# A change to a kernel

A Trainium2 kernel in raw Bass. Each change is traced through the code before it is run; then its result is given, and at the end why.

## The inputs

From the reference program:

~~~python
D_MODEL = 1024
BATCH = 1
SEQ = 512
DEPTH = 2
N_MIXERS = 2
S5_GROUP = 16
S5_GROUPS = D_MODEL // S5_GROUP
S5_STATE = 64
N_HEADS = 16
HEAD_DIM = D_MODEL // N_HEADS
IDX_HEADS = 8
IDX_DIM = 64
TOPK_MAX = 256
Q_BLOCK = 128
ROPE_THETA = 10000.0
D_FF = ((8 * D_MODEL // 3 + 255) // 256) * 256
N_S5 = (DEPTH + 1) // 2
N_DSA = DEPTH // 2
DSA_PROJ = 3 * D_MODEL + IDX_HEADS * IDX_DIM + IDX_DIM + IDX_HEADS
EPS = 1e-6
DEPTH_2 = 1
HEAD_DIM_2 = 64
MEM_LEN = 256
NORM_EPS = 1e-6
NEG = -1e30
SCALE = HEAD_DIM_2 ** -0.5
A_HEADS = 4
A_CONFIGS = ((128, 1), (512, 4), (2048, 16))
B_HEADS = 4
SB_BLOCK = 128
C_HEADS = 4
C_KV_HEADS = 2
C_WINDOW = 128
D_HEADS = 4
MOBA_BLOCK = 256
MOBA_TOPK = 3
MOBA_QCHUNK = 16
BAND_BLOCK = 128
REL_BUCKETS = 32
REL_MAX_DIST = 2048
A_BIAS_LO = 0
C_BIAS_LO = A_HEADS
D_BIAS_LO = A_HEADS + C_HEADS
REL_HEADS = A_HEADS + C_HEADS + D_HEADS
X_HEADS = 4
X_HEAD_DIM = 64
X_W = X_HEADS * X_HEAD_DIM
X_SCALE = X_HEAD_DIM ** -0.5
def setup_inputs(seed=0):
    out = dict(first_inputs(seed))
    for name, value in second_inputs(seed + 1).items():
        if name != "x":
            out[name + "_2"] = value
    return out
def setup_inputs(seed=0):
    import zlib
    import numpy as np
    out = dict(_drawn_inputs(seed))
    spreads = {}
    factors = {'s5_lambda_re': 8.0,
     'dsa_q_norm': 8.0,
     'dsa_k_norm': 8.0,
     'g_mix_2': 3.471,
     'g_group_2': 4.552,
     'sinks_2': 8.0,
     'g_cross_2': 8.0,
     'g_mem_2': 8.0,
     'g_mlp_2': 4.118,
     'g_final_2': 2.745}
    for name, (base, spread) in spreads.items():
        noise = np.random.default_rng([zlib.crc32(name.encode()), seed]).standard_normal(out[name].shape)
        drawn = base * np.exp(spread * noise) if base else spread * noise
        out[name] = jnp.asarray(drawn.astype(out[name].dtype))
    for name, factor in factors.items():
        out[name] = (out[name] * factor).astype(out[name].dtype)
    return out
~~~

## The kernel

This version passes the check below. Parts that the changes do not touch are left out, as marked.

~~~python
from contextlib import ExitStack
import numpy as np
import concourse.bass as bass
from concourse import mybir
F32 = mybir.dt.float32
F32R = mybir.dt.float32r
I32 = mybir.dt.int32
ALU = mybir.AluOpType
ACT = mybir.ActivationFunctionType
AX = mybir.AxisListType
P = 128
S = 512
# ... lines 13 to 15 left out
EPS = 1e-6
NEG = -1e30
G, GH, GP = 64, 16, 64
CH = P // GH
# ... lines 20 to 26 stand in the diff
TOPK = min(256, S // 4)
ROUNDS = TOPK // 8
DSA_W = 3 * D + NI * HD + HD + NI
FF = 2816
FT = FF // P
# ... lines 32 to 35 left out
NREL = 12
BUCKETS = 32
BIAS_W = S + P - 1
SLOT = 2048
GAINS = ["norm_mix0", "norm_mix1", "norm_ffn0", "norm_ffn1", "g_mix", "g_cross", "g_mem", "g_mlp", "g_group"]
def shape_constants():
    f = np.float32
    row, col = np.arange(P)[:, None], np.arange(P)[None, :]
    masks = np.stack([np.where(col <= row, 0, NEG), col >= row, col < row], 1).astype(f)
# ... lines 45 to 47 left out
    rope = np.stack([np.concatenate([cos, cos], 1), np.concatenate([-sin, sin], 1)])
    rope = np.ascontiguousarray(rope.reshape(2, TB, P, HD).transpose(2, 0, 1, 3))
# ... lines 50 to 54 left out
    basis = np.zeros((BUCKETS + 3, BIAS_W), f)
    basis[bucket, np.arange(BIAS_W)] = 1
    basis[BUCKETS] = np.where(times > 0, np.log(np.maximum(times, 1)), NEG)
    basis[BUCKETS + 1] = np.where((dist >= 0) & (dist < 128), 0, NEG)
    basis[BUCKETS + 2] = np.where(dist >= 0, 0, NEG)
# ... lines 60 to 67 stand in the diff
FFN_SLOT = [8, 61]
FFN_DOWN = [4, 4, 4, 4, 4, 2]
DSA_SLOT = 42
WO_SLOT = 57
# ... lines 72 to 76 left out
MLP_SLOT = [115, 131]
SLOTS = 147
FFN_TILE, HIN_TILE, MEM_TILE, XQ_TILE, MLP_TILE = [0, 22], 44, 52, 53, [54, 62]
GLU_PANEL, FFN_PANEL, DSA_PANEL, WO_PANEL, HIN_PANEL = 0, [4, 16], 6, 14, 18
MEM_PANEL, HOUT_PANEL, XO_PANEL, MLP_PANEL = 20, 21, 23, [25, 27]
FFN_HID, MLP_HID = [0, 22], [44, 52]
def program(nc, w, out):
    with ExitStack() as ctx:
        def sem(name):
            return ctx.enter_context(nc.semaphore(name))
# ... lines 87 to 92 left out
        w_hi = fixed("w_hi", [P, 2, SLOT], F32R)
        w_lo = fixed("w_lo", [P, 2, SLOT], F32R)
        arena = fixed("arena", [P, 2 * FT * S])
        spare = fixed("spare", [P, 3072])
        ident = fixed("ident", [P, P])
        masks = fixed("masks", [P, 3, P])
        sign = fixed("sign", [P, 1])
# ... lines 100 to 114 left out
        rope = fixed("rope", [P, 2, TB, HD])
        rope_q = fixed("rope_q", [P, 2, TB, HD])
        rope_k = fixed("rope_k", [P, 2, TB, HD])
# ... lines 118 to 124 left out
        PS = ctx.enter_context(nc.psum_tensor("PS", [P, 8, 512], F32))
        KB = 1024
# ... lines 127 to 129 left out
        def place(name, where, at, shape, dt=F32):
            return nc.alloc_sbuf_tensor_at(name, shape, dt, offset=region_at[where] + at)
# ... lines 132 to 134 left out
        tab_c = place("tab_c", "arena", 32 * KB, [P, G, NC])
        tab_s = place("tab_s", "arena", 48 * KB, [P, G, NC])
        b_n = place("b_n", "arena", 64 * KB, [P, G, GH])
        b_s = place("b_s", "arena", 68 * KB, [P, G, GH])
# ... lines 139 to 145 stand in the diff
        pw_is = place("pw_is", "spare", 6912, [P, G, CH + 1])
        uT = place("uT", "x_hi", 0, [P, G, NC])
        nat_b = place("nat_b", "x_lo", 0, [G, 3, GP, GH])
        nat_c = place("nat_c", "x_hi", 0, [P, NB, 3, GP])
# ... lines 150 to 170 stand in the diff
        glu_v = place("glu_v", "spare", 2 * KB, [P, 2, 256])
# ... lines 172 to 177 stand in the diff
        tmp_a = place("tmp_a", "x_res", 4 * KB, [P, GB, CH + 1, GH])
        diag = place("diag", "rope_q", 0, [P, TB, P])
        x_out = place("x_out", "x_lo", 0, [P, TB, D])
        hT_hi = place("hT_hi", "arena", 0, [P, FT, S], F32R)
# ... lines 182 to 213 left out
        basis = place("basis", "spare", 0, [BUCKETS + 3, BIAS_W])
        table = place("table", "spare", 3 * KB, [BUCKETS + 3, NREL])
# ... lines 216 to 226 left out
        w_raw = [sem("w_raw0"), sem("w_raw1")]
        w_rounded, w_split, w_used = sem("w_rounded"), sem("w_split"), sem("w_used")
        t_free, t_first = sem("t_free"), sem("t_first")
        n_free, n_ready = sem("n_free"), sem("n_ready")
        hid_act, hid_hi, hid_done = sem("hid_act"), sem("hid_hi"), sem("hid_done")
        row_sq, row_rstd, row_mean, row_norm = sem("row_sq"), sem("row_rstd"), sem("row_mean"), sem("row_norm")
        turned, x_hi_done, x_lo_done = sem("turned"), sem("x_hi_done"), sem("x_lo_done")
        glu_sig, glu_done = sem("glu_sig"), sem("glu_done")
# ... lines 235 to 250 stand in the diff
            sem("head_sq_done"), sem("head_sum"), sem("head_rstd"), sem("head_norm"), sem("head_sin"), sem("head_cos"), sem("head_done"))
        head_t, head_t_sb = sem("head_t"), sem("head_t_sb")
        ki_squared = sem("ki_squared")
        ki_sq, ki_rs, ki_done, ki_t, ki_t_sb = sem("ki_sq"), sem("ki_rs"), sem("ki_done"), sem("ki_t"), sem("ki_t_sb")
        idx_dot, idx_relu, idx_sum, idx_chosen = sem("idx_dot"), sem("idx_relu"), sem("idx_sum"), sem("idx_chosen")
        q_padded, at_dot, at_logit, at_max, at_prob, at_turn, at_turn_sb, at_pv, at_inv, at_out = (
            sem("q_padded"), sem("at_dot"), sem("at_logit"), sem("at_max"), sem("at_prob"), sem("at_turn"),
            sem("at_turn_sb"), sem("at_pv"), sem("at_inv"), sem("at_out"))
        ld_bias, bias_row, bias_row_sb, bias_out, ld_bias_t = (
            sem("ld_bias"), sem("bias_row"), sem("bias_row_sb"), sem("bias_out"), sem("ld_bias_t"))
        grp_sq, grp_rstd, grp_norm = sem("grp_sq"), sem("grp_rstd"), sem("grp_norm")
        ld_mem, mem_sq, mem_rstd, mem_norm, ld_last = sem("ld_mem"), sem("mem_sq"), sem("mem_rstd"), sem("mem_norm"), sem("ld_last")
        gains_t, gains_sb = sem("gains_t"), sem("gains_sb")
# ... lines 264 to 300 left out
        def _(sp):
# ... lines 302 to 423 left out
            sp.dma_start(g_last[:, :], w["g_final_2"].rearrange("(a d) -> a d", a=1).broadcast_to([P, D])).then_inc(ld_last, 16)
# ... lines 425 to 444 left out
        def _(pool):
            steps = [0]
            def link(ins):
                ins.then_inc(p_step, 1)
                steps[0] += 1
                pool.wait_ge(p_step, steps[0])
# ... lines 451 to 453 left out
            pool.memset(one[:, :], 1.0).then_inc(const_set, 1)
            pool.wait_ge(ld_const, 16 * 2)
            for half in range(2):
                link(pool.tensor_scalar(half_mask[:, half:half + 1], sign[:, :], 1.0 - 2 * half, 0.0, ALU.mult, ALU.max))
# ... lines 458 to 539 stand in the diff
            def split_run(g0, n):
                for g in range(g0, g0 + n):
                    if g < SLOTS:
                        split_rest(g, g % 2)
            def norm_rstd(n):
# ... lines 545 to 551 stand in the diff
            def ffn_split(layer):
                g0 = FFN_SLOT[layer] + 2
                with pool.Fori(0, FT // 2) as i:
# ... lines 555 to 566 left out
            def head_cosine(e, table, tb):
# ... lines 568 to 573 left out
                pool.tensor_tensor(head_c[:, e % 2, :].rearrange("p (h d) -> p h d", d=HD),
                                   head_n[:, e % 3, :].rearrange("p (h d) -> p h d", d=HD),
                                   table[:, 0, tb, :].unsqueeze(1).broadcast_to([P, 8, HD]), ALU.mult).then_inc(head_cos, 1)
# ... lines 577 to 655 left out
                split_run(g0 + MT // 2, MT // 2)
            norm_rstd(6)
        @block.scalar
# ... lines 659 to 664 stand in the diff
            def link(ins):
                ins.then_inc(a_step, 1)
                steps[0] += 1
                act.wait_ge(a_step, steps[0])
            def square(first, last):
                act.wait_ge(ld_x, 16)
                for s in range(first, last):
                    if s >= 1:
                        act.wait_ge(s5_sq, s)
                    act.activation(junk[:, :], xp[:, s, :], ACT.Square, accum_out=ssq[0:NC, s:s + 1]).then_inc(s5_sq, 1)
            act.wait_ge(s5_nat, 1)
            act.activation(small[:, 1:3, :].rearrange("p a g -> p (a g)"), PS[:, 0, 0:2 * G], ACT.Copy).then_inc(s5_nat_sb, 1)
            act.wait_ge(s5_nat, 2)
            act.activation(b_n[:, :, :].rearrange("p g h -> p h g"),
                           PS[:, 1:3, :].rearrange("p b (h g) -> p (b h) g", g=G), ACT.Copy).then_inc(s5_nat_sb, 1)
            act.wait_ge(s5_nat, 3)
            act.activation(b_s[:, :, :].rearrange("p g h -> p h g"),
                           PS[:, 3:5, :].rearrange("p b (h g) -> p (b h) g", g=G), ACT.Copy).then_inc(s5_nat_sb, 1)
            act.wait_ge(s5_ang, 1)
            act.activation(small[:, 12, :], small[:, 11, :], ACT.Sin).then_inc(s5_sin, 1)
            act.activation(small[:, 13, :], small[:, 11, :], ACT.Sin, scale=0.5).then_inc(s5_sin, 1)
            square(0, CH)
            act.dma_start(masks[:, :, :], w["c_masks"]).then_inc(ld_late, 16)
# ... lines 688 to 690 left out
                act.dma_start(gain_rows[row:row + n, :], w[name].rearrange("a (k p) -> (a k) p", p=P)).then_inc(ld_late, 16)
                row += n
            act.dma_start(rope[:, :, :, :], w["c_rope"]).then_inc(ld_qk, 16)
# ... lines 694 to 699 stand in the diff
            act.activation(c_s[:, 0:G // 2, :].rearrange("p g h -> p (g h)"), PS[:, 7, :], ACT.Copy).then_inc(s5_nat_sb, 1)
            act.wait_ge(s5_nat, 6)
            act.activation(c_s[:, G // 2:G, :].rearrange("p g h -> p (g h)"), PS[:, 1, :], ACT.Copy).then_inc(s5_nat_sb, 1)
            act.wait_ge(gains_t, 1)
            act.activation(gains[:, :], PS[:, 0, 0:len(GAINS) * KT], ACT.Copy).then_inc(gains_sb, 1)
            act.wait_ge(s5_rstd, 1)
            for s in range(CH):
                act.activation(u[:, :, s, :], xp[:, s, :].rearrange("p (g h) -> p g h", h=GH), ACT.Copy,
                               scale=rstd[0:NC, s:s + 1]).then_inc(s5_u, 1)
            def gelu(b):
                act.wait_ge(s5_y, b + 1)
                act.activation(y[:, b, :, :].rearrange("p t (g h) -> p g t h", h=GH),
                               PS[0:NC, 6:8, :].rearrange("p b (g t h) -> p (b g) t h", t=CH, h=GH), ACT.Gelu_apprx_tanh).then_inc(s5_gelu, 1)
            def decay_out(b):
# ... lines 714 to 742 stand in the diff
                    o, i = dst[:, k, 0:width], PS[:, k % banks, 0:width]
                    if view:
                        o, i = view(o, i)
                    act.activation(o, i, ACT.Copy, scale=1.0 if gain is None else gains[:, gain * KT + k:gain * KT + k + 1]).then_inc(x_hi_done, 1)
            def round_slot(g, par, use):
# ... lines 748 to 750 left out
                act.activation(w_hi[:, par, :], raw[:, par, :], ACT.Copy).then_inc(w_rounded, 1)
# ... lines 752 to 756 left out
            act.wait_ge(s5_v, NB)
# ... lines 758 to 775 left out
            def norm_sq(n, sem_x, value):
                for tb in range(TB):
# ... lines 778 to 780 left out
                    act.activation(sq_junk[:, :], x_res[:, tb, :], ACT.Square, accum_out=ssq[:, tb:tb + 1]).then_inc(row_sq, 1)
# ... lines 782 to 784 left out
            def ffn_act(layer):
                g0, t0, h0 = FFN_SLOT[layer], FFN_TILE[layer], FFN_HID[layer]
# ... lines 787 to 965 left out
            for part in range(MLP_PARTS):
                g0, t0, h0 = MLP_SLOT[part], MLP_TILE[part], MLP_HID[part]
# ... lines 968 to 980 left out
        def _(dve):
            steps = [0]
            def link(ins):
                ins.then_inc(v_step, 1)
                steps[0] += 1
                dve.wait_ge(v_step, steps[0])
            def pt(i):
                return small[:, i, :]
            tt, ts, stt = dve.tensor_tensor, dve.tensor_scalar, dve.scalar_tensor_tensor
            dve.wait_ge(const_set, 1)
# ... lines 991 to 1006 left out
            dve.wait_ge(s5_nat_sb, 1)
# ... lines 1008 to 1012 left out
            link(dve.tensor_copy(pt(6), pt(5).bitcast(I32)))
            link(stt(pt(9), pt(6), -6.28125, pt(9), ALU.mult, ALU.add))
            link(stt(pt(9), pt(6), -1.9353071795864769e-3, pt(9), ALU.mult, ALU.add))
            ts(pt(11), pt(9), 3.1415925, -3.1415925, ALU.min, ALU.max).then_inc(s5_ang, 1)
# ... lines 1017 to 1023 stand in the diff
            link(dve.memset(pw_i[:, :, 0], 0.0))
            link(tt(pt(4), pt(8), pt(8), ALU.mult))
            link(tt(pt(4), pt(4), pt(4), ALU.mult))
            link(tt(r8[:, :], pt(4), pt(4), ALU.mult))
# ... lines 1028 to 1033 left out
            link(tt(pt(16), pw_i[:, :, 1], pt(2), ALU.mult))
            link(tt(pt(15), pt(15), pt(16), ALU.add))
            link(tt(pt(15), pt(15), pt(4), ALU.mult))
            link(tt(pt(16), pw_i[:, :, 1], pt(1), ALU.mult))
# ... lines 1038 to 1057 stand in the diff
                link(tt(s1, x_r, y_i, ALU.mult))
                link(tt(s2, x_i, y_r, ALU.mult))
                link(tt(o_i, s1, s2, ALU.add))
            for lo, n, e in ((1, 1, 1), (1, 2, 2), (1, 4, 4)):
                cmul(pw_r[:, :, lo + e:lo + e + n], pw_i[:, :, lo + e:lo + e + n],
# ... lines 1063 to 1099 stand in the diff
                o = out_a[b % 3]
                gs = slice(GB * b, GB * b + GB)
# ... lines 1102 to 1108 stand in the diff
            def input_map(b):
                gs = slice(GB * b, GB * b + GB)
                p_re, p_im = (t[:, gs, 0:CH][:, :, ::-1].unsqueeze(3).broadcast_to([P, GB, CH, GH]) for t in (pw_r, pw_is))
                if b >= 1:
                    dve.wait_ge(s5_int, b)
                    dve.wait_ge(s5_outa, b)
# ... lines 1115 to 1153 stand in the diff
                    dve.wait_ge(x_hi_done, j0 + k + 1)
                    o, h, i = lo[:, k, 0:width], f32(hi[:, k, 0:width]), PS[:, k % banks, 0:width]
                    if view:
                        (o, i), (h, i) = view(o, i), view(h, i)
                        tt(o, i, h, ALU.subtract).then_inc(x_lo_done, 1)
                    else:
                        s = 1.0 if gain is None else gains[:, gain * KT + k:gain * KT + k + 1]
                        stt(o, i, s, h, ALU.mult, ALU.subtract).then_inc(x_lo_done, 1)
            turn_lo(0, KT, view=chunk_view)
            def norm_row(n, tb):
                dve.wait_ge(row_rstd, TB * n + tb + 1)
                if n == 6:
                    dve.wait_ge(ld_last, 16)
                    stt(x_out[:, tb, :], x_res[:, tb, :], rstd[:, tb:tb + 1], g_last[:, :], ALU.mult, ALU.mult).then_inc(x_final, 1)
                    return
                ts(diag[:, tb, :], ident[:, :], rstd[:, tb:tb + 1], None, ALU.mult).then_inc(row_norm, 1)
# ... lines 1170 to 1177 left out
            for e in range(4 * TB):
# ... lines 1179 to 1183 left out
                tt(xs, xs, glu_v[:, e % 2, :], ALU.add).then_inc(glu_done, 1)
# ... lines 1185 to 1187 left out
            def add_panel(ni, g_done, cols, extra=0, norm=None):
                for tb in range(TB):
# ... lines 1190 to 1193 left out
                    tt(x_res[:, tb, cols], x_res[:, tb, cols], PS[:, 4 + tb, :], ALU.add).then_inc(n_free, 1)
                    if norm is not None:
                        norm_after(norm, tb)
            def ffn_dve(layer):
                t0, h0 = FFN_TILE[layer], FFN_HID[layer]
# ... lines 1199 to 1241 left out
            def head_sine(e, table, tb):
                pi = e // TB
# ... lines 1244 to 1311 left out
            for j in range(4):
                table = rope_q if j < 2 else rope_k
# ... lines 1314 to 1339 left out
            def attend_dve(units, u0, stick=False):
                n = len(units)
                for t in range(n + 3):
                    if t < n:
                        cols, add, sink = units[t][1].shape[1], units[t][2], units[t][6]
# ... lines 1345 to 1403 left out
            for j in range(2):
                for tb in range(TB):
# ... lines 1406 to 1410 left out
                    tt(xs, xs, PS[:, 4 + tb, :], ALU.add).then_inc(n_free, 1)
# ... lines 1412 to 1414 left out
            for part in range(MLP_PARTS):
                g0, t0, h0 = MLP_SLOT[part], MLP_TILE[part], MLP_HID[part]
                with dve.Fori(0, MT // 4) as i:
                    for j in range(2):
# ... lines 1419 to 1421 left out
                        dve.wait_ge(t_free, i * 2 + (t0 + j + 3))
                        tt(gb, gb, gb, ALU.mult).then_inc(hid_act, 1)
                        dve.wait_ge(hid_act, i * 2 + (h0 + j + 1))
                        dve.tensor_copy(hi, gb).then_inc(hid_hi, 1)
                        dve.wait_ge(hid_hi, i * 2 + (h0 + j + 1))
                        tt(hT_lo[:, bass.ds(i * 4 + 2 * j, 2), :], gb, f32(hi), ALU.subtract).then_inc(hid_done, 1)
# ... lines 1428 to 1432 left out
        def _(pe):
            mm, tr = pe.matmul, pe.transpose
# ... lines 1435 to 1450 left out
            for b in range(NB // 2):
                ins = tr(PS[:, 7, P * b:P * b + P], nat_c[:, b, 1:3, :].rearrange("g a p -> g (a p)"), ident[:, :])
            ins.then_inc(s5_nat, 1)
            pe.wait_ge(s5_nat_sb, 2)
# ... lines 1455 to 1481 stand in the diff
                pe.wait_ge(s5_skip, 1)
                for g in range(GB):
                    o = PS[0:GH, g // 4, P * (g % 4):P * (g % 4) + P]
                    mm(o, b_n[:, GB * b + g, :], out_a[b % 3][:, g, 0:CH, :].rearrange("p t h -> p (t h)"), start=True, stop=False)
                    ins = mm(o[:, 0:GH], ident[0:GH, 0:GH], skip[:, GB * b + g, :], start=False, stop=True)
                ins.then_inc(s5_lag, 1)
            def s5_in(b):
                pe.wait_ge(s5_int_sb, b + 1)
# ... lines 1490 to 1501 stand in the diff
                    pe.wait_ge(s5_lag_sb, 1)
                if q == 2:
                    pe.wait_ge(s5_int_sb, 1)
                for g in range(GB):
                    ins = tr(PS[:, q, NC * g:NC * g + NC], u[:, GB * q + g, :, :].rearrange("p t h -> p (t h)"), id64)
# ... lines 1507 to 1512 stand in the diff
                    if b >= 4:
                        pe.wait_ge(x_lo_done, b - 3)
                    for s in range(CH):
# ... lines 1516 to 1527 stand in the diff
                for n, (a, c) in enumerate(((wgt_hi, x_hi), (wgt_lo, x_hi), (wgt_hi, x_lo))):
                    ins = mm(o, a if weights_stay else c, c if weights_stay else a,
                             start=first and n == 0, stop=last and n == 2)
# ... lines 1531 to 1589 left out
            def ffn_pe(layer, turns):
                g0, t0, h0 = FFN_SLOT[layer], FFN_TILE[layer], FFN_HID[layer]
# ... lines 1592 to 1729 left out
            for part in range(MLP_PARTS):
                g0, t0, h0 = MLP_SLOT[part], MLP_TILE[part], MLP_HID[part]
# ... lines 1732 to 1763 left out
~~~

## The check

Each version is built for the chip and then run in the instruction-level simulator with its race detector on. The run must end, and the outputs must be finite and agree with the reference within bounds. A version can fail by a data race, a semaphore race, a deadlock, NaN or inf, wrong values, a read of memory that it has not written, or a refusal by the build. The simulator fills memory that was never written with NaN and refuses most reads of bytes that still belong to an earlier tile.

## Change 1, to the kernel above

~~~diff
--- before.py
+++ after.py
@@ -20,7 +20,7 @@
 NC = S // CH
 GB = P // GH
 NB = G // GB
-POOL_TABLES = 3
+TABS = 4
 HD = 64
 NH = 16
 NI = 8
@@ -60,8 +60,10 @@
     pick = np.zeros((3, NREL), f)
     pick[np.arange(NREL) // 4, np.arange(NREL)] = 1
     sign = np.where(np.arange(P) < GP, 1, -1).astype(f)[:, None]
+    swap = np.roll(np.eye(P, dtype=f), GP, 1)
+    rot = np.concatenate([-sign * swap, sign * swap, swap, np.broadcast_to(np.arange(NC, dtype=f), (P, NC))], 1)
     return {
-        "c_ident": np.eye(P, dtype=f), "c_masks": masks, "c_rope": rope, "c_basis": basis, "c_pick": pick,
+        "c_rot": np.ascontiguousarray(rot), "c_ident": np.eye(P, dtype=f), "c_masks": masks, "c_rope": rope, "c_basis": basis, "c_pick": pick,
         "c_sign": sign,
     }
 GLU_SLOT, GLU_SLOTS = 0, 8
@@ -139,7 +141,7 @@
         c_n = place("c_n", "arena", 72 * KB, [P, G, GH])
         c_s = place("c_s", "arena", 76 * KB, [P, G, GH])
         decay = place("decay", "arena", 80 * KB, [P, GB, NC])
-        tmp_b = place("tmp_b", "arena", 82 * KB, [P, GB, CH, GH])
+        small = place("small", "arena", 82 * KB, [P, 18, G])
         pw_r = place("pw_r", "spare", 0, [P, G, CH + 1])
         pw_i = place("pw_i", "spare", 2304, [P, G, CH + 1])
         pw_rs = place("pw_rs", "spare", 4608, [P, G, CH + 1])
@@ -150,21 +152,16 @@
         nat_l = place("nat_l", "x_lo", 12 * KB, [G, 2, 2, GP])
         out_a = [place("out_a0", "x_lo", 0, [P, GB, CH + 1, GH]), place("out_a1", "x_res", 8704, [P, GB, CH + 1, GH]),
                  place("out_a2", "raw", 8 * KB, [P, GB, CH + 1, GH])]
-        out_b = place("out_b", "w_lo", 12 * KB, [P, GB, CH, GH])
         in_w = place("in_w", "x_lo", 4608, [P, GB, CH, GH])
-        small = place("small", "w_hi", 0, [P, 32, G])
         in_t = place("in_t", "w_hi", 0, [P, GB, 2, GP])
-        in_s = place("in_s", "w_hi", 4 * KB, [P, GB, 2, GP])
         taps = place("taps", "w_hi", 8 * KB, [P, GB, CH, GH])
         lag = place("lag", "w_hi", 12 * KB, [GH, GB, CH, GH])
         bar = place("bar", "w_lo", 0, [P, 2, G, GH])
         prod1 = place("prod1", "w_lo", 0, [P, G, NC // 4])
         prod2 = place("prod2", "w_lo", 4 * KB, [P, G, NC // 4])
-        part1 = place("part1", "w_lo", 0, [P, GB, NC // 2])
-        part2 = place("part2", "w_lo", 4 * KB, [P, GB, NC // 2])
-        spin_p = place("spin_p", "spare", 9216, [P, 6, G])
-        half_p = [place("half_p0", "x_lo", 8704, [P, (G - GB * POOL_TABLES) * NC // 4]), place("half_p1", "x_lo", 12 * KB, [P, (G - GB * POOL_TABLES) * NC // 4])]
-        spin = place("spin", "rope_q", 0, [P, 6, G])
+        rot = place("rot", "rope_k", 0, [P, 3, P])
+        chunk_no = place("chunk_no", "rope_k", 3 * P * 4, [P, NC])
+        turns_i = place("turns_i", "arena", 48 * KB, [P, G, NC], I32)
         v1 = place("v1", "w_lo", 0, [P, GB, NC])
         v2 = place("v2", "w_lo", 2 * KB, [P, GB, NC])
         glu_sg = place("glu_sg", "spare", 0, [P, 2, 256])
@@ -172,6 +169,7 @@
         z = place("z", "w_lo", 4 * KB, [P, GB, NC])
         cz = place("cz", "w_lo", 8 * KB, [P, GB, NC])
         sz = place("sz", "w_lo", 10 * KB, [P, GB, NC])
+        states = place("states", "w_lo", 12 * KB, [P, GB, NC])
         skip = place("skip", "x_res", 0, [GH, G, GH])
         junk = place("junk", "x_res", 4 * KB, [NC, D])
         g_row = place("g_row", "x_res", 8 * KB, [P, D])
@@ -235,16 +233,16 @@
         v_step, a_step, p_step = sem("v_step"), sem("a_step"), sem("p_step")
         ld_x, ld_lam, ld_b, ld_c, ld_rows, ld_const, ld_late, ld_res, stored = (
             sem("ld_x"), sem("ld_lam"), sem("ld_b"), sem("ld_c"), sem("ld_rows"), sem("ld_const"), sem("ld_late"), sem("ld_res"), sem("stored"))
-        s5_q, s5_b_read, s5_bs_read, s5_bs = (
-            sem("s5_q"), sem("s5_b_read"), sem("s5_bs_read"), sem("s5_bs"))
-        const_set = sem("const_set")
+        s5_bs_read, s5_bn, s5_swap, s5_bs = sem("s5_bs_read"), sem("s5_bn"), sem("s5_swap"), sem("s5_bs")
+        const_set, ld_rot = sem("const_set"), sem("ld_rot")
         s5_sq, s5_rstd, s5_u, s5_ut, s5_ut_sb = sem("s5_sq"), sem("s5_rstd"), sem("s5_u"), sem("s5_ut"), sem("s5_ut_sb")
         s5_nat, s5_nat_sb, s5_ang, s5_sin = sem("s5_nat"), sem("s5_nat_sb"), sem("s5_ang"), sem("s5_sin")
-        s5_par, s5_outa, s5_outb, s5_inw, s5_dec, s5_skip = sem("s5_par"), sem("s5_outa"), sem("s5_outb"), sem("s5_inw"), sem("s5_dec"), sem("s5_skip")
-        s5_step, s5_spin, s5_tab, s5_half = sem("s5_step"), sem("s5_spin"), sem("s5_tab"), sem("s5_half")
+        s5_outa, s5_inw, s5_dec, s5_skip = sem("s5_outa"), sem("s5_inw"), sem("s5_dec"), sem("s5_skip")
+        s5_turns, s5_half_sin, s5_first = sem("s5_turns"), sem("s5_half_sin"), sem("s5_first")
         s5_lag, s5_lag_sb, s5_taps, s5_zero = sem("s5_lag"), sem("s5_lag_sb"), sem("s5_taps"), sem("s5_zero")
-        s5_int, s5_int_sb, s5_v, s5_rot, s5_cz, s5_y, s5_gelu = (
-            sem("s5_int"), sem("s5_int_sb"), sem("s5_v"), sem("s5_rot"), sem("s5_cz"), sem("s5_y"), sem("s5_gelu"))
+        s5_int, s5_int_sb, s5_v, s5_rot, s5_w, s5_cz, s5_x, s5_x_sb, s5_y, s5_gelu = (
+            sem("s5_int"), sem("s5_int_sb"), sem("s5_v"), sem("s5_rot"), sem("s5_w"), sem("s5_cz"), sem("s5_x"), sem("s5_x_sb"),
+            sem("s5_y"), sem("s5_gelu"))
         x_final = sem("x_final")
         ld_qk, qk_tables = sem("ld_qk"), sem("qk_tables")
         head_sq_done, head_sum, head_rstd, head_norm, head_sin, head_cos, head_done = (
@@ -458,82 +456,12 @@
             def rsqrt(dst, src, n, scale, parts=P):
                 link(pool.tensor_scalar(dst, src, scale, EPS, ALU.mult, ALU.add))
                 return pool.tensor_tensor(dst, dst, half_neg[0:parts, 0:n], ALU.pow)
-            pool.wait_ge(s5_q, 1)
-            pool.wait_ge(s5_nat_sb, 3)
-            q_re, q_im = (small[:, i, :].unsqueeze(2).broadcast_to([P, G, GH]) for i in (15, 16))
-            b_im = tmp_b[:, :, :, :].rearrange("p a k h -> p (a k) h")
-            pool.tensor_tensor(b_im, b_n[:, :, :], q_im, ALU.mult).then_inc(s5_b_read, 1)
-            pool.wait_ge(s5_bs_read, 1)
-            link(pool.tensor_tensor(b_s[:, :, :], b_s[:, :, :], q_re, ALU.mult))
-            pool.wait_ge(s5_b_read, 1)
-            link(pool.tensor_tensor(b_s[:, :, :], b_s[:, :, :], b_im, ALU.add))
             pool.wait_ge(s5_sq, CH)
             rsqrt(rstd[0:NC, 0:CH], ssq[0:NC, 0:CH], CH, 1.0 / D, NC).then_inc(s5_rstd, 1)
             pool.wait_ge(ld_rows, 32)
             gain = g_row[:, :].rearrange("p (g h) -> p g h", h=GH)
             link(pool.tensor_tensor(skip[:, :, :], skip[:, :, :], gain[0:GH], ALU.mult))
-            pool.tensor_tensor(b_s[:, :, :], b_s[:, :, :], gain, ALU.mult).then_inc(s5_bs, 1)
             pool.tensor_tensor(skip[:, :, :], skip[:, :, :], ident[0:GH, 0:GH].unsqueeze(1).broadcast_to([GH, G, GH]), ALU.mult).then_inc(s5_skip, 1)
-            def output_rest(b):
-                gs = slice(GB * b, GB * b + GB)
-                cn = c_n[:, gs, :].unsqueeze(2).broadcast_to([P, GB, CH, GH])
-                cs = c_s[:, gs, :].unsqueeze(2).broadcast_to([P, GB, CH, GH])
-                pr = pw_r[:, gs, 1:CH + 1].unsqueeze(3).broadcast_to([P, GB, CH, GH])
-                pi = pw_is[:, gs, 1:CH + 1].unsqueeze(3).broadcast_to([P, GB, CH, GH])
-                if b >= 1:
-                    pool.wait_ge(s5_y, b)
-                link(pool.tensor_tensor(out_b[:, :, :, :], cn, pi, ALU.mult))
-                link(pool.tensor_tensor(tmp_b[:, :, :, :], cs, pr, ALU.mult))
-                pool.tensor_tensor(out_b[:, :, :, :], out_b[:, :, :, :], tmp_b[:, :, :, :], ALU.subtract).then_inc(s5_outb, 1)
-                pool.wait_ge(s5_outb, b + 1)
-            def rotated(o_r, o_i, x_r, x_i, y_r, y_i, groups, n):
-                y_r, y_i = (y.unsqueeze(2).broadcast_to([P, groups, n]) for y in (y_r, y_i))
-                h0, h1 = (h[:, 0:groups * n].rearrange("p (g n) -> p g n", n=n) for h in half_p)
-                link(pool.tensor_tensor(h0, x_r, y_r, ALU.mult))
-                link(pool.tensor_tensor(h1, x_i, y_i, ALU.mult))
-                link(pool.tensor_tensor(o_r, h0, h1, ALU.subtract))
-                link(pool.tensor_tensor(h0, x_r, y_i, ALU.mult))
-                link(pool.tensor_tensor(h1, x_i, y_r, ALU.mult))
-                return pool.tensor_tensor(o_i, h0, h1, ALU.add)
-            def spin_at(k):
-                return spin_p[:, 2 * (k % 2), :], spin_p[:, 2 * (k % 2) + 1, :]
-            def squared(k, c0, s0):
-                c1, s1 = spin_at(k + 1)
-                t0, t1 = spin_p[:, 4, :], spin_p[:, 5, :]
-                link(pool.tensor_tensor(t0, c0, c0, ALU.mult))
-                link(pool.tensor_tensor(t1, s0, s0, ALU.mult))
-                link(pool.tensor_tensor(c1, t0, t1, ALU.subtract))
-                link(pool.tensor_tensor(t0, c0, s0, ALU.mult))
-                return pool.tensor_scalar(s1, t0, 2.0, None, ALU.mult)
-            def second_half(b):
-                gs, n = slice(GB * b, GB * b + GB), NC // 2
-                c0, s0 = spin_at(8)
-                rotated(tab_c[:, gs, n:NC], tab_s[:, gs, n:NC], tab_c[:, gs, 0:n], tab_s[:, gs, 0:n],
-                        c0[:, gs], s0[:, gs], GB, n).then_inc(s5_half, 1)
-                pool.wait_ge(s5_half, b)
-            pool.wait_ge(s5_step, 1)
-            squared(0, small[:, 14, :], small[:, 12, :]).then_inc(s5_spin, 1)
-            pool.wait_ge(s5_spin, 1)
-            pool.wait_ge(s5_u, CH)
-            for k in range(1, 3):
-                link(squared(k, *spin_at(k)))
-            gs = slice(GB * POOL_TABLES, G)
-            link(pool.memset(tab_c[:, gs, 0:1], 1.0))
-            link(pool.memset(tab_s[:, gs, 0:1], 0.0))
-            for k in range(3, 8):
-                n = 1 << (k - 3)
-                c0, s0 = spin_at(k)
-                link(rotated(tab_c[:, gs, n:2 * n], tab_s[:, gs, n:2 * n], tab_c[:, gs, 0:n], tab_s[:, gs, 0:n],
-                             c0[:, gs], s0[:, gs], G - GB * POOL_TABLES, n))
-                link(squared(k, c0, s0))
-            pool.wait_ge(s5_par, 1)
-            output_rest(0)
-            pool.wait_ge(s5_tab, 1)
-            second_half(1)
-            for b in range(1, NB):
-                output_rest(b)
-                if b + 1 < NB:
-                    second_half(b + 1)
             def split_rest(g, par):
                 pool.wait_ge(w_rounded, g + 1)
                 pool.tensor_tensor(w_lo[:, par, :], raw[:, par, :], f32(w_hi[:, par, :]), ALU.subtract).then_inc(w_split, 1)
@@ -545,7 +473,7 @@
                 for tb in range(TB):
                     pool.wait_ge(row_sq, TB * n + tb + 1)
                     rsqrt(rstd[:, tb:tb + 1], ssq[:, tb:tb + 1], 1, 1.0 / D).then_inc(row_rstd, 1)
-            pool.wait_ge(s5_cz, NB)
+            pool.wait_ge(s5_x, NB)
             split_run(0, 1 + GLU_SLOTS)
             norm_rstd(0)
             split_run(1 + GLU_SLOTS, 1)
@@ -659,6 +587,7 @@
         def _(act):
             act.dma_start(ident[:, :], w["c_ident"]).then_inc(ld_const, 16)
             act.dma_start(sign[:, :], w["c_sign"]).then_inc(ld_const, 16)
+            act.dma_start(rope_k[:, :, :, :].rearrange("p a b d -> p (a b d)")[:, 0:3 * P + NC], w["c_rot"]).then_inc(ld_rot, 16)
             act.wait_ge(ld_const, 16 * 2)
             act.activation(warm[:, :], sign[:, :], ACT.Copy)
             steps = [0]
@@ -694,6 +623,8 @@
             for j, name in enumerate(("dsa_q_norm", "dsa_k_norm")):
                 act.dma_start(gain_qk[:, j, :], w[name][0:1, :].broadcast_to([P, HD])).then_inc(ld_qk, 16)
             act.dma_start(sinks[:, :], w["sinks_2"][0:1, :].broadcast_to([P, 4])).then_inc(ld_qk, 16)
+            act.wait_ge(s5_swap, 1)
+            act.activation(b_s[:, :, :].rearrange("p g h -> p (g h)"), PS[:, 3:5, :].rearrange("p b n -> p (b n)"), ACT.Copy).then_inc(s5_bs, 1)
             act.wait_ge(s5_nat, 4)
             act.activation(c_n[:, :, :].rearrange("p g h -> p (g h)"), PS[:, 5:7, :].rearrange("p b n -> p (b n)"), ACT.Copy).then_inc(s5_nat_sb, 1)
             act.wait_ge(s5_nat, 5)
@@ -714,29 +645,47 @@
                 if b >= 1:
                     act.wait_ge(s5_cz, b)
                 act.activation(decay[:, :, 1:NC], r8[:, GB * b:GB * b + GB].unsqueeze(2).broadcast_to([P, GB, NC - 1]), ACT.Copy).then_inc(s5_dec, 1)
-            def maps_out(b):
+            def in_map_out(b):
                 act.wait_ge(s5_int, b + 1)
                 if b >= 1:
                     act.wait_ge(s5_v, b)
-                pt = PS[:, 2:4, :].rearrange("p b (g r q) -> p (b g) r q", r=2, q=GP)
-                act.activation(in_t[:, :, :, :], pt, ACT.Copy)
-                act.activation(in_s[:, :, 0, :], pt[:, :, 1, :], ACT.Copy)
-                act.activation(in_s[:, :, 1, :], pt[:, :, 0, :], ACT.Copy, scale=-1.0).then_inc(s5_int_sb, 1)
+                act.activation(in_t[:, :, :, :], PS[:, 2:4, :].rearrange("p b (g r q) -> p (b g) r q", r=2, q=GP), ACT.Copy).then_inc(s5_int_sb, 1)
+            def lag_out(b):
                 act.wait_ge(s5_lag, b + 1)
                 if b >= 1:
                     act.wait_ge(s5_taps, 16 * CH * b)
                 act.activation(lag[:, :, :, :].rearrange("p g t h -> p (g t h)"),
                                PS[0:GH, 0:2, :].rearrange("p b n -> p (b n)"), ACT.Copy).then_inc(s5_lag_sb, 1)
-            act.wait_ge(s5_spin, 1)
-            maps_out(0)
+            def states_out(b):
+                act.wait_ge(s5_x, b + 1)
+                if b >= 1:
+                    act.wait_ge(s5_y, b)
+                act.activation(states[:, :, :].rearrange("p g c -> p (g c)"), PS[:, 5, :], ACT.Copy).then_inc(s5_x_sb, 1)
+            def table(k):
+                gs = slice(G // TABS * k, G // TABS * (k + 1))
+                act.wait_ge(s5_turns, 1)
+                act.activation(tab_s[:, gs, :], tab_c[:, gs, :], ACT.Sin, scale=6.283185)
+                act.activation(tab_c[:, gs, :], tab_c[:, gs, :], ACT.Sin, scale=3.1415925).then_inc(s5_half_sin, 1)
+                act.wait_ge(s5_half_sin, 2 * k + 1)
+                act.activation(tab_c[:, gs, :], tab_c[:, gs, :], ACT.Square, scale=2.0 ** 0.5).then_inc(s5_half_sin, 1)
+            in_map_out(0)
+            lag_out(0)
             for q in range(8):
                 act.wait_ge(s5_ut, q + 1)
                 act.activation(uT[:, GB * q:GB * q + GB, :].rearrange("p g c -> p (g c)"), PS[:, q, :], ACT.Copy).then_inc(s5_ut_sb, 1)
             decay_out(0)
-            for b in range(1, NB):
-                maps_out(b)
-                decay_out(b)
-                gelu(b - 1)
+            table(0)
+            in_map_out(1)
+            for k in range(1, TABS):
+                table(k)
+            for b in range(NB - 1):
+                lag_out(b + 1)
+                states_out(b)
+                decay_out(b + 1)
+                if b + 2 < NB:
+                    in_map_out(b + 2)
+                gelu(b)
+            states_out(NB - 1)
             def turn_hi(j0, n, gain=None, width=S, dst=xT_hi, view=None, banks=4, k0=0):
                 for k in range(k0, n):
                     act.wait_ge(turned, j0 + k + 1)
@@ -1017,7 +966,7 @@
             dve.wait_ge(s5_sin, 2)
             link(tt(pt(14), pt(13), pt(13), ALU.mult))
             link(ts(pt(14), pt(14), -2.0, 1.0, ALU.mult, ALU.add))
-            dve.memset(decay[:, :, 0:1], 0.0).then_inc(s5_step, 1)
+            dve.memset(decay[:, :, 0:1], 0.0).then_inc(s5_first, 1)
             link(tt(pw_r[:, :, 1], pt(8), pt(14), ALU.mult))
             link(tt(pw_i[:, :, 1], pt(8), pt(12), ALU.mult))
             link(dve.memset(pw_r[:, :, 0], 1.0))
@@ -1038,20 +987,19 @@
             link(tt(pt(17), pt(5), pt(2), ALU.mult))
             link(tt(pt(16), pt(16), pt(17), ALU.subtract))
             link(tt(pt(16), pt(16), pt(4), ALU.mult))
-            ts(pt(16), pt(16), sign[:, 0:1], None, ALU.mult).then_inc(s5_q, 1)
+            link(ts(pt(16), pt(16), sign[:, 0:1], None, ALU.mult))
             qr = pt(15).unsqueeze(2).broadcast_to([P, G, GH])
             qi = pt(16).unsqueeze(2).broadcast_to([P, G, GH])
-            dve.wait_ge(s5_q, 1)
             dve.wait_ge(s5_nat_sb, 3)
             link(tt(bar[:, 0, :, :], b_n[:, :, :], qr, ALU.mult))
             tt(bar[:, 1, :, :], b_s[:, :, :], qi, ALU.mult).then_inc(s5_bs_read, 1)
             dve.wait_ge(s5_bs_read, 1)
-            dve.wait_ge(s5_b_read, 1)
             link(tt(b_n[:, :, :], bar[:, 0, :, :], bar[:, 1, :, :], ALU.subtract))
             dve.wait_ge(ld_rows, 32)
-            link(tt(b_n[:, :, :], b_n[:, :, :], g_row[:, :].rearrange("p (g h) -> p g h", h=GH), ALU.mult))
-            def cmul(o_r, o_i, x_r, x_i, y_r, y_i, n, s1, s2, groups=G):
-                y_r, y_i = (y.unsqueeze(2).broadcast_to([P, groups, n]) for y in (y_r, y_i))
+            tt(b_n[:, :, :], b_n[:, :, :], g_row[:, :].rearrange("p (g h) -> p g h", h=GH), ALU.mult).then_inc(s5_bn, 1)
+            dve.wait_ge(s5_bn, 1)
+            def cmul(o_r, o_i, x_r, x_i, y_r, y_i, n, s1, s2):
+                y_r, y_i = (y.unsqueeze(2).broadcast_to([P, G, n]) for y in (y_r, y_i))
                 link(tt(s1, x_r, y_r, ALU.mult))
                 link(tt(s2, x_i, y_i, ALU.mult))
                 link(tt(o_r, s1, s2, ALU.subtract))
@@ -1063,37 +1011,21 @@
                      pw_r[:, :, lo:lo + n], pw_i[:, :, lo:lo + n], pw_r[:, :, e], pw_i[:, :, e], n,
                      prod1[:, :, 0:n], prod2[:, :, 0:n])
             link(ts(pw_rs[:, :, :], pw_r[:, :, :], sign[:, 0:1], None, ALU.mult))
-            ts(pw_is[:, :, :], pw_i[:, :, :], sign[:, 0:1], -1.0, ALU.mult, ALU.mult).then_inc(s5_par, 1)
-            def spin_pair(k):
-                return spin[:, 2 * (k % 2), :], spin[:, 2 * (k % 2) + 1, :]
-            def square_spin(k, c0, s0):
-                c1, s1 = spin_pair(k + 1)
-                t0, t1 = spin[:, 4, :], spin[:, 5, :]
-                link(tt(t0, c0, c0, ALU.mult))
-                link(tt(t1, s0, s0, ALU.mult))
-                link(tt(c1, t0, t1, ALU.subtract))
-                link(tt(t0, c0, s0, ALU.mult))
-                link(ts(s1, t0, 2.0, None, ALU.mult))
-            square_spin(0, pt(14), pt(12))
-            def chunk_tables():
-                for k in range(1, 3):
-                    square_spin(k, *spin_pair(k))
-                gs = slice(0, GB * POOL_TABLES)
-                link(dve.memset(tab_c[:, gs, 0:1], 1.0))
-                link(dve.memset(tab_s[:, gs, 0:1], 0.0))
-                for k in range(3, 8):
-                    n = 1 << (k - 3)
-                    c0, s0 = spin_pair(k)
-                    cmul(tab_c[:, gs, n:2 * n], tab_s[:, gs, n:2 * n], tab_c[:, gs, 0:n], tab_s[:, gs, 0:n], c0[:, gs], s0[:, gs], n,
-                         prod1[:, gs, 0:n], prod2[:, gs, 0:n], GB * POOL_TABLES)
-                    square_spin(k, c0, s0)
-                gs, n = slice(0, GB), NC // 2
-                c0, s0 = spin_pair(8)
-                cmul(tab_c[:, gs, n:NC], tab_s[:, gs, n:NC], tab_c[:, gs, 0:n], tab_s[:, gs, 0:n], c0[:, gs], s0[:, gs], n,
-                     part1[:, :, :], part2[:, :, :], GB)
-                link(dve.memset(cz[:, :, 0:1], 0.0))
-                dve.memset(sz[:, :, 0:1], 0.0).then_inc(s5_tab, 1)
-                dve.wait_ge(s5_tab, 1)
+            link(ts(pw_is[:, :, :], pw_i[:, :, :], sign[:, 0:1], -1.0, ALU.mult, ALU.mult))
+            cycles = CH / (2 * np.pi)
+            link(ts(pt(10), pt(11), cycles, None, ALU.mult))
+            link(ts(pt(5).bitcast(I32), pt(11), cycles, None, ALU.mult))
+            link(stt(pt(10), pt(5).bitcast(I32), -1.0, pt(10), ALU.mult, ALU.add))
+            def chunk_turns():
+                dve.wait_ge(s5_u, CH)
+                dve.wait_ge(ld_rot, 16)
+                link(tt(tab_c[:, :, :], pt(10).unsqueeze(2).broadcast_to([P, G, NC]), chunk_no[:, :].unsqueeze(1).broadcast_to([P, G, NC]), ALU.mult))
+                link(ts(turns_i[:, :, :], tab_c[:, :, :], 1.0, None, ALU.mult))
+                tt(tab_c[:, :, :], tab_c[:, :, :], turns_i[:, :, :], ALU.subtract).then_inc(s5_turns, 1)
+            def cosines(k):
+                gs = slice(G // TABS * k, G // TABS * (k + 1))
+                dve.wait_ge(s5_half_sin, 2 * k + 2)
+                link(ts(tab_c[:, gs, :], tab_c[:, gs, :], -1.0, 1.0, ALU.mult, ALU.add))
             def over_k(ap, b, n):
                 return ap[:, GB * b:GB * b + GB, :].unsqueeze(2).broadcast_to([P, GB, n, GH])
             def output_map(b):
@@ -1102,7 +1034,7 @@
                 p_re, p_im = (t[:, gs, 0:CH + 1].unsqueeze(3).broadcast_to([P, GB, CH + 1, GH]) for t in (pw_rs, pw_i))
                 if b >= 3:
                     dve.wait_ge(s5_y, b - 2)
-                dve.wait_ge(s5_inw, min(b + 1, NB))
+                dve.wait_ge(s5_inw, b + 1)
                 link(tt(o[:, :, :, :], over_k(c_n, b, CH + 1), p_re, ALU.mult))
                 link(tt(tmp_a[:, :, :, :], over_k(c_s, b, CH + 1), p_im, ALU.mult))
                 tt(o[:, :, :, :], o[:, :, :, :], tmp_a[:, :, :, :], ALU.subtract).then_inc(s5_outa, 1)
@@ -1115,39 +1047,45 @@
                 link(tt(in_w[:, :, :, :], over_k(b_n, b, CH), p_re, ALU.mult))
                 link(tt(tmp_a[:, :, 0:CH, :], over_k(b_s, b, CH), p_im, ALU.mult))
                 tt(in_w[:, :, :, :], in_w[:, :, :, :], tmp_a[:, :, 0:CH, :], ALU.add).then_inc(s5_inw, 1)
-            def chunk_scan(b):
+            def rotate_in(b):
                 gs = slice(GB * b, GB * b + GB)
+                ps_v = PS[:, 4, :].rearrange("p (g c) -> p g c", c=NC)
                 dve.wait_ge(s5_v, b + 1)
                 if b >= 1:
-                    dve.wait_ge(s5_half, b)
-                ps_v = PS[:, 4, :].rearrange("p (g c) -> p g c", c=NC)
-                ps_s = PS[:, 5, :].rearrange("p (g c) -> p g c", c=NC)
-                link(tt(v1[:, :, :], ps_v, tab_c[:, gs, :], ALU.mult))
-                tt(v2[:, :, :], ps_s, tab_s[:, gs, :], ALU.mult).then_inc(s5_rot, 1)
-                dve.wait_ge(s5_rot, b + 1)
-                link(tt(v1[:, :, :], v1[:, :, :], v2[:, :, :], ALU.add))
+                    dve.wait_ge(s5_w, b)
+                tt(v1[:, :, :], ps_v, tab_c[:, gs, :], ALU.mult)
+                tt(v2[:, :, :], ps_v, tab_s[:, gs, :], ALU.mult).then_inc(s5_rot, 1)
+            def scan_chunks(b):
+                gs = slice(GB * b, GB * b + GB)
+                dve.wait_ge(s5_w, b + 1)
                 dve.wait_ge(s5_dec, b + 1)
                 if b >= 1:
                     dve.wait_ge(s5_cz, b)
                 link(dve.tensor_tensor_scan(z[:, :, :].rearrange("p g c -> p (g c)"),
-                                            decay[:, :, :].rearrange("p g c -> p (g c)"),
-                                            v1[:, :, :].rearrange("p g c -> p (g c)"), 0.0, ALU.mult, ALU.add))
+                                            decay[:, :, :].rearrange("p g c -> p (g c)"), PS[:, 5, :], 0.0, ALU.mult, ALU.add))
                 if b >= 1:
-                    dve.wait_ge(s5_y, b)
-                link(tt(cz[:, :, 1:NC], z[:, :, 0:NC - 1], tab_c[:, gs, 0:NC - 1], ALU.mult))
+                    dve.wait_ge(s5_x, b)
+                tt(cz[:, :, 1:NC], z[:, :, 0:NC - 1], tab_c[:, gs, 0:NC - 1], ALU.mult)
                 tt(sz[:, :, 1:NC], z[:, :, 0:NC - 1], tab_s[:, gs, 0:NC - 1], ALU.mult).then_inc(s5_cz, 1)
             dve.wait_ge(s5_bs, 1)
             dve.wait_ge(s5_nat_sb, 6)
             dve.wait_ge(s5_sq, CH)
-            for b in range(2):
-                input_map(b)
-                output_map(b)
-            dve.wait_ge(s5_u, CH)
-            chunk_tables()
+            input_map(0)
+            output_map(0)
+            chunk_turns()
+            input_map(1)
+            output_map(1)
+            link(dve.memset(cz[:, :, 0:1], 0.0))
+            link(dve.memset(sz[:, :, 0:1], 0.0))
+            cosines(0)
             for b in range(NB):
-                chunk_scan(b)
+                rotate_in(b)
                 if b + 2 < NB:
                     input_map(b + 2)
+                if b + 1 < TABS:
+                    cosines(b + 1)
+                scan_chunks(b)
+                if b + 2 < NB:
                     output_map(b + 2)
             def turn_lo(j0, n, gain=None, width=S, hi=xT_hi, lo=xT_lo, view=None, banks=4):
                 for k in range(n):
@@ -1455,27 +1393,31 @@
             for b in range(NB // 2):
                 ins = tr(PS[:, 1, P * b:P * b + P], nat_c[:, NB // 2 + b, 1:3, :].rearrange("g a p -> g (a p)"), ident[:, :])
             ins.then_inc(s5_nat, 1)
+            pe.wait_ge(s5_bn, 1)
+            pe.wait_ge(ld_rot, 16)
+            for b in range(2):
+                ins = mm(PS[:, 3 + b, :], rot[:, 2, :], b_n[:, 32 * b:32 * b + 32, :].rearrange("p g h -> p (g h)"), start=True, stop=True)
+            ins.then_inc(s5_swap, 1)
             pe.wait_ge(ld_late, 16 * 8)
             tr(PS[:, 0, 0:len(GAINS) * KT], gain_rows[:, :], ident[0:len(GAINS) * KT, 0:len(GAINS) * KT]).then_inc(gains_t, 1)
             def s5_out(b):
-                pe.wait_ge(s5_cz, b + 1)
-                pe.wait_ge(s5_outb, b + 1)
+                pe.wait_ge(s5_x_sb, b + 1)
                 pe.wait_ge(s5_taps, 16 * CH * (b + 1))
                 if b >= 1:
                     pe.wait_ge(s5_gelu, b)
                 for g in range(GB):
                     o = PS[0:NC, 6 + g // 4, P * (g % 4):P * (g % 4) + P]
                     mm(o, uT[:, GB * b + g, :], taps[:, g, :, :].rearrange("p t h -> p (t h)"), start=True, stop=False)
-                    mm(o, cz[:, g, :], out_a[b % 3][:, g, 1:CH + 1, :].rearrange("p t h -> p (t h)"), start=False, stop=False)
-                    ins = mm(o, sz[:, g, :], out_b[:, g, :, :].rearrange("p t h -> p (t h)"), start=False, stop=True)
+                    ins = mm(o, states[:, g, :], out_a[b % 3][:, g, 1:CH + 1, :].rearrange("p t h -> p (t h)"), start=False, stop=True)
                 ins.then_inc(s5_y, 1)
-            def s5_maps(b):
+            def s5_in_turn(b):
                 pe.wait_ge(s5_inw, b + 1)
                 if b >= 1:
                     pe.wait_ge(s5_int_sb, b)
                 for g in range(GB):
                     ins = tr(PS[:, 2 + g // 4, P * (g % 4):P * (g % 4) + P], in_w[:, g, :, :].rearrange("p s h -> p (s h)"), ident[:, :])
                 ins.then_inc(s5_int, 1)
+            def s5_lags(b):
                 pe.wait_ge(s5_outa, b + 1)
                 if b >= 1:
                     pe.wait_ge(s5_lag_sb, b)
@@ -1490,12 +1432,23 @@
                 if b >= 1:
                     pe.wait_ge(s5_rot, b)
                 for g in range(GB):
-                    mm(PS[:, 4, NC * g:NC * g + NC], in_t[:, g, :, :].rearrange("p r q -> p (r q)"), uT[:, GB * b + g, :], start=True, stop=True)
-                    ins = mm(PS[:, 5, NC * g:NC * g + NC], in_s[:, g, :, :].rearrange("p r q -> p (r q)"), uT[:, GB * b + g, :], start=True, stop=True)
+                    ins = mm(PS[:, 4, NC * g:NC * g + NC], in_t[:, g, :, :].rearrange("p r q -> p (r q)"), uT[:, GB * b + g, :], start=True, stop=True)
                 ins.then_inc(s5_v, 1)
+            def s5_rotate_in(b):
+                pe.wait_ge(s5_rot, b + 1)
+                if b >= 1:
+                    pe.wait_ge(s5_x_sb, b)
+                mm(PS[:, 5, :], ident[:, :], v1[:, :, :].rearrange("p g c -> p (g c)"), start=True, stop=False)
+                mm(PS[:, 5, :], rot[:, 0, :], v2[:, :, :].rearrange("p g c -> p (g c)"), start=False, stop=True).then_inc(s5_w, 1)
+            def s5_rotate_out(b):
+                pe.wait_ge(s5_cz, b + 1)
+                mm(PS[:, 5, :], ident[:, :], cz[:, :, :].rearrange("p g c -> p (g c)"), start=True, stop=False)
+                mm(PS[:, 5, :], rot[:, 1, :], sz[:, :, :].rearrange("p g c -> p (g c)"), start=False, stop=True).then_inc(s5_x, 1)
             pe.wait_ge(s5_nat_sb, 6)
             pe.wait_ge(gains_sb, 1)
-            s5_maps(0)
+            pe.wait_ge(s5_bs, 1)
+            s5_in_turn(0)
+            s5_lags(0)
             pe.wait_ge(s5_u, CH)
             for q in range(8):
                 if q == 0:
@@ -1507,6 +1460,7 @@
                 ins.then_inc(s5_ut, 1)
             pe.wait_ge(s5_ut_sb, 8)
             s5_in(0)
+            s5_in_turn(1)
             def s5_turn(first, last):
                 for b in range(first, last):
                     pe.wait_ge(s5_gelu, b + 1)
@@ -1516,12 +1470,16 @@
                         ins = tr(PS[:, b % 4, NC * s:NC * s + NC], y[:, b, s, :], id64)
                     ins.then_inc(turned, 1)
             for b in range(NB):
+                s5_rotate_in(b)
                 if b + 1 < NB:
-                    s5_maps(b + 1)
                     s5_in(b + 1)
+                    s5_lags(b + 1)
                 else:
                     pe.wait_ge(s5_lag_sb, NB)
                     s5_turn(0, 4)
+                s5_rotate_out(b)
+                if b + 2 < NB:
+                    s5_in_turn(b + 2)
                 s5_out(b)
             s5_turn(4, NB)
             def three(o, wgt_hi, wgt_lo, x_hi, x_lo, weights_stay, first, last):
~~~

### Trace

Step 1, the hunks in order.
- `POOL_TABLES` becomes `TABS = 4`.
- `c_rot` is a new constant: three 128×128 matrices, then the chunk numbers.
- `small` moves to arena 82 KB. `out_b`, `in_s`, `tmp_b`, the spins and the halves go. `rot` and `chunk_no` lie in `rope_k`, `turns_i` on `tab_s`, `states` at w_lo 12 KB.
- Semaphores: `s5_q`, `s5_b_read`, `s5_outb`, `s5_spin`, `s5_half`, `s5_par` and others go. `s5_bn`, `s5_swap`, `ld_rot`, `s5_turns`, `s5_half_sin`, `s5_first`, `s5_w`, `s5_x`, `s5_x_sb` arrive.
- Pool loses its `b_s`, output and table work, and later waits `s5_x` instead of `s5_cz`.
- ACT loads `c_rot`, copies the swapped `b_s` from PS banks 3 and 4, makes the sine tables and copies states from bank 5.
- DVE finishes `b_n`, makes chunk turns and splits the scan in two.
- PE adds the swap and two rotations in bank 5, and splits `s5_maps`.

Step 2, sizes. NC = 64, GB = 8, NB = 8, CH = 8. `small` takes 18·64·4 = 4608 bytes from 82 KB, ending at 86.5 KB. The arena holds 2·22·512·4 = 88 KB. The highest printed index is `pt(17)`, inside 18. `c_rot` fills 448 floats, 1792 bytes of the 2048 in `rope_k`. `states` ends at 14 KB of 16 KB. All fit.

Step 3, the rotation matrices. `swap[k, m]` is 1 at m = (k+64) mod 128. A matmul is `lhsT.T @ rhs`, so `rot[:, 0]` gives out[m] = -sign[m+64]·v2[m+64] = sign[m]·v2[m+64]. The real half gets v_r·c + v_i·s and the imaginary half v_i·c - v_r·s, matching the old `in_s` with its -1. `rot[:, 1]` gives real z_r·c - z_i·s and imaginary z_i·c + z_r·s. Multiplying that state by `out_a`, which holds the real part of C·p·x, replaces the old cz and sz pair. The algebra agrees.

Step 4, the swapped `b_s`. Old: b_s·q_re + b_n·q_im, times gain. New b_n at m+64 is b_n[m+64]·qr - b_s[m+64]·qi[m+64]. With the sign folded into qi this equals b_s[m]·qr + b_n[m]·qi[m]. Each matmul covers 32·16 = 512 columns, one bank. PE waits `s5_bn`, which follows DVE's wait on `s5_nat_sb` 3, so ACT has left banks 3 and 4. `pe.wait_ge(s5_bs, 1)` stands before `s5_in_turn(0)` rewrites bank 3.

Step 5, who orders what through `s5_bs`? In the old code Pool incremented it, on `tensor_tensor(b_s, b_s, gain)`, after the linked multiply of `skip` by `gain[0:GH]`. So `dve.wait_ge(s5_bs, 1)` also told DVE that Pool had finished with `g_row`. Now ACT increments it: `act.activation(b_s ...).then_inc(s5_bs, 1)`, behind `s5_swap`, behind `s5_bn`, which is DVE's own. Pool is no longer in that chain.

Does that matter for memory? `g_row` is x_res bytes 8192 to 12288. `tmp_a` starts at x_res 4096 with 8·9·16·4 = 4608 bytes and ends at 8704. They share bytes 8192 to 8704. `input_map(0)` writes `tmp_a[:, :, 0:CH, :]`. Group 7 starts at element 1008, so its entries from element 1024 through 1135 hit bytes 8192 to 8640 on all partitions. Pool reads `g_row` on partitions 0 to 15 in `link(pool.tensor_tensor(skip, skip, gain[0:GH], ALU.mult))`, whose first 112 gains are exactly those bytes.

Step 6, could another wait order the two? DVE before `input_map(0)` waits `s5_bs` 1 (ACT), `s5_nat_sb` 6 (ACT) and `s5_sq` CH (ACT). With b = 0 the waits on `s5_int` and `s5_outa` are skipped. ACT before `s5_nat_sb` 6 waits for `s5_swap` and `s5_nat`; its `s5_rstd` wait comes later, and even that increment precedes Pool's skip multiply. PE before `s5_swap` waits `s5_bn` and `ld_rot`; its `s5_skip` wait is in `s5_lags`. DVE's own `ld_rows` wait orders only the load of `g_row`. No Pool completion reaches DVE here. The first write of `in_w` gives some delay but no order.

The times give no order either. Pool starts after `s5_sq` CH, does two small operations, then reads 1024 elements; DVE waits for the same value of `s5_sq` but also for `s5_bs` 1 and `s5_nat_sb` 6, does one 1024-element product and then writes `tmp_a`. This is an unordered write against a read. It also threatens the value: a gain replaced before Pool reads it spoils `skip`.

Step 7, the same loss for `out_a1` at x_res 8704, also over `g_row`. `output_map(1)` comes after `s5_u` CH, which includes `s5_rstd` but not the skip multiply. `s5_int` 1 needs `s5_inw` and PE's earlier waits, not `s5_skip`. It too is unordered by the printed waits.

Step 8, the tables. pt(10) becomes t minus its rounded value, in [-0.5, 0.5] if the integer write rounds. The product with `chunk_no` is reduced the same way, and 0.5·6.283185 = 3.1415925 stays under π. Cosine is 1 - 2·sin², from `Square` with scale √2 and the last `ts`. `tab_s` is written over `turns_i` only after `s5_turns`. Each table covers 16 groups, two values of b; cosines 0 precedes `rotate_in(0)` and cosines 1 precedes `rotate_in(2)`. ACT's in-place second sine waits for `s5_half_sin` 2k+1 before the square. These close.

Step 9, bank 5 and the loop. At b = 0: `s5_w` 1, scan, `s5_cz` 1, `s5_rotate_out`, `s5_x` 1, copy, `s5_x_sb` 1. At b = 1 PE waits `s5_x_sb` 1 before bank 5, and DVE waits `s5_w` 1 before `v1`. `cz` is rewritten only after `s5_x` b. The last trip, b = 7, needs `s5_w` 8 and `s5_x` 8, both reached. For deadlock at b = 3: `s5_in(4)` needs `s5_int_sb` 5, from `in_map_out(4)` after `s5_cz` 3, already met; `s5_in_turn(5)` needs `input_map(5)`, which waits `s5_int` 5. No cycle shows.

Step 10, the tail. Pool's `s5_x` NB covers v1, cz and sz, but PE's last `s5_out` still reads `states` at w_lo 12 KB, inside parity 1. That depends on the left-out waits before `w_rounded` 2, so it stays undecided. The overwrite of `rope_k` is likewise not printed.

Step 11, weighing. The arithmetic, the sizes and the new loop hold. The lost order between Pool's read of `g_row` and DVE's write of `tmp_a` is present on every run and is met first, before the chunk loop. The forecast is a data race in SBUF at x_res bytes 8192 to 8640; wrong skip values would be its consequence.

Verdict before the run: it fails with a data race (chance of passing: 7 in 100).

### Result

The version read memory that it had not written, or went out of bounds.

~~~text
RuntimeError: Attempt to read data for sbuf tensor rot_78 (id: 71) accessed memory that's potentially conflicting with
  - rope_k (line 90, 
~~~

## Trying a fix

The message, cut after "(line 90,", refuses a read of rot_78 because its bytes belong to rope_k. ACT fills them through `rope_k[...][:, 0:3 * P + NC]`, changed by the added `c_rot` load. PE then reads the same bytes as `rot[:, 2, :]` in the swap, before anything wrote under the name `rot`. `chunk_no` has the same slip: its first DVE read would come from bytes 1536 to 1791 of rope_k. A repair must write each tensor through its own name, so the load is split in two, and both `ld_rot` waits must count 32. Changing the load is better than reading through `rope_k`, since one place serves all readers. Separately, the `g_row` overwrite of steps 5 to 7 remains behind this fault; one DVE wait on `s5_skip` orders Pool's read before `tmp_a` and `out_a1`.

~~~diff
--- before.py
+++ after.py
@@ -588,5 +588,6 @@
             act.dma_start(ident[:, :], w["c_ident"]).then_inc(ld_const, 16)
             act.dma_start(sign[:, :], w["c_sign"]).then_inc(ld_const, 16)
-            act.dma_start(rope_k[:, :, :, :].rearrange("p a b d -> p (a b d)")[:, 0:3 * P + NC], w["c_rot"]).then_inc(ld_rot, 16)
+            act.dma_start(rot[:, :, :].rearrange("p a m -> p (a m)"), w["c_rot"][:, 0:3 * P]).then_inc(ld_rot, 16)
+            act.dma_start(chunk_no[:, :], w["c_rot"][:, 3 * P:3 * P + NC]).then_inc(ld_rot, 16)
             act.wait_ge(ld_const, 16 * 2)
             act.activation(warm[:, :], sign[:, :], ACT.Copy)
@@ -1019,5 +1020,5 @@
             def chunk_turns():
                 dve.wait_ge(s5_u, CH)
-                dve.wait_ge(ld_rot, 16)
+                dve.wait_ge(ld_rot, 16 * 2)
                 link(tt(tab_c[:, :, :], pt(10).unsqueeze(2).broadcast_to([P, G, NC]), chunk_no[:, :].unsqueeze(1).broadcast_to([P, G, NC]), ALU.mult))
                 link(ts(turns_i[:, :, :], tab_c[:, :, :], 1.0, None, ALU.mult))
@@ -1071,4 +1072,5 @@
             dve.wait_ge(s5_nat_sb, 6)
             dve.wait_ge(s5_sq, CH)
+            dve.wait_ge(s5_skip, 1)
             input_map(0)
             output_map(0)
@@ -1395,5 +1397,5 @@
             ins.then_inc(s5_nat, 1)
             pe.wait_ge(s5_bn, 1)
-            pe.wait_ge(ld_rot, 16)
+            pe.wait_ge(ld_rot, 16 * 2)
             for b in range(2):
                 ins = mm(PS[:, 3 + b, :], rot[:, 2, :], b_n[:, 32 * b:32 * b + 32, :].rearrange("p g h -> p (g h)"), start=True, stop=True)
~~~

The two loads cover 384 and 64 columns under the names that PE and DVE read, and a count of 32 proves both landed. Pool reaches `s5_skip` from `s5_sq` and `ld_rows` without needing DVE's maps, so the new wait closes no cycle. What remains is the unprinted later writes of `rope_k`, the left-out waits before the later write of w_lo parity 1 over `states`, and the integer rounding of the turns. Those likely hold, so passing is more likely than not. Chance of passing: 77 in 100.

The patched version passed the check.

The run confirms that writing through `rot` and `chunk_no` satisfies the check; the patched version was not run on a chip. For the refusal it only quiets the check: the same bytes land in the same places. The `s5_skip` wait cures the unordered overwrite of `g_row`, though no run tested it alone. It also waits for Pool's `ident` multiply, which does not read `g_row`. Writing each tensor through its own name is not the only repair, although the try says "must": by the same rule, reading the bytes through `rope_k` would also do. The forecast for the patch rested partly on left-out lines, the later writes of `rope_k` and the waits before that of `w_lo`.

## Why change 1 failed

The check states the deciding rule: most reads of bytes that still belong to an earlier tile are refused; here the wait on `ld_rot` did not lift that. By the code, a chip would have read the right bytes; not run there.

The second rule is that a write over `g_row` must be ordered after Pool's read of it. Before the change Pool's own increment of `s5_bs` gave DVE that order.

The trace in hindsight. Step 2's sizes are right, but it closed on the fit of `c_rot` in `rope_k` without asking whether a write through `rope_k` supplies `rot`. Steps 3 and 4 used `rot` without asking for its writer. Step 8 did the same with `chunk_no`, so its "These close" is false for this checker. Under the ownership rule, reads of them were bound to be refused.

Step 11 said the `g_row` race "is met first". The swap matmul comes before `s5_bs`, which DVE awaits before `input_map(0)`, so the refusal comes earlier, and the data race that step 11 forecast was not the result.

The race in steps 5 to 7 holds in the printed waits, and its numbers recount: group 7 starts at element 7·144 = 1008. The failing run stopped before reaching it, so no run showed it; the patched version orders it with `dve.wait_ge(s5_skip, 1)`.

To carry over. When a change places a new tensor over an existing one, check that each read goes through the name that last wrote the bytes; a matching offset and a semaphore wait do not satisfy this checker. When a semaphore's increment moves to another engine, list what else its old position ordered.
